# A change to a kernel

A Trainium2 kernel in raw Bass. Each change is traced through the code before it is run; then its result is given, and at the end why.

## The inputs

From the reference program:

~~~python
D_MODEL = 1024
BATCH = 1
SEQ = 128
DEPTH = 1
DEC_BATCH = 1
DEC_SEQ = 512
PAST_LEN = 128
F32 = jnp.float32
GRID_W = 64
EPS = 1e-6
FNET_W = 256
FNET_GROUPS = 4
LRU_W = 256
LRU_BLOCKS = 4
LRU_CONV = 4
LRU_C = 8.0
SC_W = 256
SC_CONV = 3
MLA_HEADS = 8
Q_LORA = 384
KV_LORA = 256
NOPE = 64
ROPE = 32
V_DIM = 64
QK_DIM = NOPE + ROPE
MLA_OUT = MLA_HEADS * V_DIM
N_FREQ = ROPE // 4
ROPE_BASE = 10000.0
ATTN_SCALE = QK_DIM ** -0.5
Q_BLOCK = 128
N_BRANCH = 4
IN_WIDTHS = (FNET_W, LRU_W, LRU_W, SC_W, SC_W, SC_W, Q_LORA, KV_LORA, ROPE)
D_IN = FNET_W + 2 * LRU_W + 3 * SC_W + Q_LORA + KV_LORA + ROPE
N_GROUPS = 4
EXP_PER_GROUP = 8
N_EXPERTS = N_GROUPS * EXP_PER_GROUP
TOP_K = 2
D_EXPERT = 256
kernel_name = 'hybrid_diffusion_prefix_trunk_step'
~~~

The reference program's inputs, by name, type and shape:

~~~text
x_prompt: float32 [1, 128, 1024]
x_sample: float32 [1, 512, 1024]
cache_ckv: float32 [1, 1, 128, 256]
cache_krope: float32 [1, 1, 128, 32]
state_rglru: float32 [1, 1, 2, 256]
c: float32 [1, 1024]
c_ctx: float32 [1024]
norm1_g: float32 [1, 1024]
norm2_g: float32 [1, 1024]
w_ada: float32 [1, 1024, 6144]
b_ada: float32 [1, 6144]
w_in: float32 [1, 1024, 2208]
lru_conv: float32 [1, 4, 256]
lru_wa: float32 [1, 2, 4, 64, 64]
lru_ba: float32 [1, 2, 256]
lru_wx: float32 [1, 2, 4, 64, 64]
lru_bx: float32 [1, 2, 256]
lru_lam: float32 [1, 2, 256]
sc_conv: float32 [1, 3, 256]
g_qa: float32 [1, 384]
w_qb: float32 [1, 384, 8, 96]
g_kva: float32 [1, 256]
w_kvb: float32 [1, 256, 8, 128]
g_qn: float32 [1, 96]
g_kn: float32 [1, 96]
w_pf: float32 [1, 256, 1024]
w_pl: float32 [1, 256, 1024]
w_ps: float32 [1, 256, 1024]
w_pm: float32 [1, 512, 1024]
w_gate: float32 [1, 1024, 4096]
w_out: float32 [1, 1024, 1024]
w_gr: float32 [1, 1024, 4]
b_gr: float32 [1, 4]
w_er: float32 [1, 1024, 32]
b_er: float32 [1, 32]
w1: float32 [1, 32, 1024, 256]
w3: float32 [1, 32, 1024, 256]
w2: float32 [1, 32, 256, 1024]
~~~

## The kernel

This version passes the check below. Parts that the changes do not touch are left out, as marked.

~~~python
from contextlib import ExitStack
import numpy as np
import concourse.bass as bass
from concourse import mybir
P = 128
D = 1024
KD = D // P
NLAT = 512
NCTX = 128
NT = NLAT + NCTX
TT = NT // P
LT = NLAT // P
# ... lines 13 to 16 left out
NOPE, ROPE, VD = 64, 32, 64
QK = NOPE + ROPE
HALF = ROPE // 2
# ... lines 20 to 28 left out
FE = 256
C = 64
PAIRS = NE // 2
XCH = (2 * NT - 1) // C
XBLOCK = 4
NX = P
MAIN = NE * C
# ... lines 36 to 48 left out
RING = 4096
EW = KD * 2 * FE + 2 * D
W13 = KD * 2 * FE
# ... lines 52 to 64 left out
CONST, NCONST = columns([("ident", P), ("tri", P), ("cos", LT * HALF), ("sin", LT * HALF), ("rev4", NG),
                         ("rev8", NE8), ("ebase", NE), ("xio", NX), ("tok", TT), ("cs64", 2 * P),
                         ("dftc", 2 * P)])
ROWS, NROWS = columns([("gk", ROPE), ("gq", ROPE), ("br", LOGITS)])
TINY, NTINY = columns([("ss1", TT), ("ss2", 2 * TT), ("ssq", 2 * TT), ("sskr", KT), ("rs", 16), ("mhalf", 10),
# ... lines 70 to 83 left out
JOB = {n: i for i, (n, _) in enumerate(FRONT)}
def filled_count(name):
    return JOB[name] + 1
def drained_count(n):
    return sum(d for i, (_, d) in enumerate(FRONT[:n + 1]) if i % 4 == n % 4)
# ... lines 89 to 93 left out
USE = {n: (slot, i) for slot, names in enumerate(RING_USES) for i, n in enumerate(names)}
# ... lines 95 to 100 left out
UNITS_E = [(EXPERT[2 * p], EXPERT[2 * p + 1]) for p in range(PAIRS)]
UNITS_E.insert(EXTRA, (None,))
LAST = len(UNITS_E) - 1
STREAM = [(u, e) for u, es in enumerate(UNITS_E) for e in es]
AT = [[i for i, (w, _) in enumerate(STREAM) if w == u] for u in range(LAST + 1)]
TAB_COL = [u if u < EXTRA else PAIRS if u == EXTRA else u - 1 for u in range(LAST + 1)]
NBUF = 6
H_SLOT = (1, 3)
BRANCH = [(0, 2), (2, 4), (4, 6), (6, 10)]
HK, HT = KD // 2, NT // 2
GATE_UNITS = KD // 2 * 4
def build(nc, a, out):
    ctx = ExitStack()
    with ctx:
        def sb(name, n, dt=F32):
            return ctx.enter_context(nc.sbuf_tensor(name, [P, n], dt))
        def sem(name):
            return ctx.enter_context(nc.semaphore(name))
        def view(t, at, *shape):
# ... lines 120 to 123 left out
            return v.rearrange(f"p ({' '.join(names)}) -> p {' '.join(names)}",
                               **{x: s for x, s in zip(names[1:], shape[1:])})
        psum = ctx.enter_context(nc.psum_tensor("psum", [P, 4, 1024], F32))
# ... lines 127 to 160 left out
        x_hT_sb = view(r_t, 4 * FE, 2, C)
        x_gate = view(r_t, 4 * FE + 2 * C, FE)
# ... lines 163 to 201 left out
        wexp = [[x[:, 0:W13], x[:, W13:EW]] for x in (r_a, r_c, r_w, r_ys, r_bv)]
        wexp.append([r_h[:, 0:W13], r_h[:, W13:W13 + D], r_ys[:, EW:EW + D]])
        x_wexp = r_bv[:, 0:EW]
        x_rows = xg[:, (LAST - 1) % 2, :]
        slot_g2 = [sqbuf[:, 0:512], r_d[:, 2 * D:2 * D + 512]]
        col_hot = view(r_t, 0, 2, TT, PAIRS, 3)
        xgT = [view(r_ckv, 0, KD, P), view(r_lru, 0, KD, P)]
        x_xgT = view(r_ckv, D, KD, C)
# ... lines 210 to 213 left out
        consts = sb("consts", NCONST)
        rows = sb("rows", NROWS)
# ... lines 216 to 252 left out
        def const(name):
            return consts[:, CONST[name][0]:CONST[name][1]]
        def row(name):
            return rows[:, ROWS[name][0]:ROWS[name][1]]
        def tiny(name, i=0, n=None):
            lo, hi = TINY[name]
            return tinys[:, lo + i:(lo + i + n) if n else hi]
# ... lines 260 to 264 left out
        ident, tri = const("ident"), const("tri")
        rank_of = consts[:, CONST["cos"][0]:CONST["sin"][1]]
# ... lines 267 to 276 left out
        table_d = nc.dram_tensor("table_scratch", [2 * (TCOLS - PAIRS) + XBLOCK, C, 3], I32, kind="Internal").ap()
        loaded = {n: sem("loaded_" + n) for n in ("cond", "cols", "x0", "x1", "consts", "rows", "lruw", "cache", "wr", "wkv",
# ... lines 279 to 297 left out
        s_gtanh = sem("gelu_tanh")
        s_fin = sem("fin_ready")
        s_ysc = sem("ys_conv")
        s_ys = sem("ys_ready")
        s_gelu = sem("gelu_ready")
        s_yl = sem("yl_ready")
        s_ssq = sem("qkv_squares")
        s_rq = sem("qkv_rstd")
        s_qn = sem("qkv_normed")
        s_krr = sem("kr_rotated")
        s_ksq = sem("kr_squares")
        s_kss = sem("head_squares")
        s_krs = sem("head_sums")
        s_hr = sem("head_rstd")
        s_qrope = sem("q_tails_turned")
        s_tok = sem("tokbuf_ready")
        s_rowsT = sem("rowsT_ready")
        s_rowsd = sem("rows_stored")
        s_S = sem("scores_filled")
        s_nmx = sem("max_ready")
        s_prob = sem("probs_ready")
        s_T = sem("probT_filled")
        s_pT = sem("probT_ready")
        s_V = sem("pv_filled")
        s_ri = sem("sum_inverted")
        s_bc = sem("inverse_spread")
        s_bcd = sem("inverse_taken")
        s_oTd = sem("oT_ready")
        s_h1m = sem("h1_mixed")
        s_wm = sem("weights_mixed")
        s_P = sem("gate_product")
        s_keep = sem("product_kept")
        s_gadd = sem("gate_summed")
        s_gth = sem("gate_ready")
        s_R = sem("branch_filled")
        s_mrg = sem("branch_taken")
        s_add = sem("branch_added")
        s_mdone = sem("merged_ready")
        s_wo = sem("wout_filled")
        s_x1 = sem("x1_ready")
        s_sq2 = sem("x1_squares")
        s_var = sem("variance_ready")
        s_r2 = sem("rstd2_ready")
        s_h2 = sem("h2_ready")
        s_h2d = [sem("h2_early_stored"), sem("h2_late_stored")]
        s_ht = sem("x1T_filled")
        s_htd = sem("x1T_ready")
        s_lg = sem("logit_halves_filled")
        s_lgd = sem("logits_taken")
        s_wb = sem("shift_diagonal_ready")
        s_wr = sem("router_weights_ready")
        s_ract = sem("router_exp")
        s_rexp = sem("router_exp_in")
        s_onehot = sem("onehot_ready")
        s_cum = sem("counts_ready")
        s_pre = sem("prefix_filled")
        s_cnt = sem("totals_filled")
        s_cntd = sem("totals_taken")
        s_slot = sem("slots_ready")
        s_sel = sem("selectors_ready")
        s_tabf = sem("table_filled")
        s_tab = sem("table_ready")
        s_xsel = sem("overflow_selectors_ready")
# ... lines 361 to 367 stand in the diff
        s_g2 = sem("slot_g2_ready")
        xg_loaded = [sem(f"xg_loaded{i}") for i in range(2)]
        s_xT = sem("xgT_filled")
        s_xTd = sem("xgT_ready")
        s_A = sem("hidden_filled")
        s_eth = sem("expert_tanh")
        s_e1 = sem("expert_gated")
        s_hid = sem("hidden_ready")
        s_hf = sem("hiddenT_filled")
        s_hT = sem("hiddenT_ready")
        s_Y = sem("y_filled")
        s_yd = sem("y_scaled")
        y_stored = sem("y_added")
        s_out = sem("outputs_stored")
        x_idx, x_w, x_in = sem("x_index"), sem("x_weights"), sem("x_tokens")
        x_T, x_Td, x_A, x_th, x_g, x_h = (sem("x_filledT"), sem("x_readyT"), sem("x_hidden"), sem("x_tanh"),
                                          sem("x_gated"), sem("x_hidden_ready"))
        x_hf, x_hT = sem("x_hiddenT_filled"), sem("x_hiddenT_ready")
        x_pause, x_go = sem("x_paused"), sem("x_chunk_may_start")
        x_g2 = sem("x_slot_g2")
        x_Y, x_yd, x_st = sem("x_yfilled"), sem("x_ytaken"), sem("x_stored")
        act_step, dve_step, pool_step = sem("act_step"), sem("dve_step"), sem("pool_step")
        def stepper(eng, s):
            n = [0]
            def step(ins):
                n[0] += 1
                ins.then_inc(s, 1)
                eng.wait_ge(s, n[0])
            return step
        def take(eng, name):
            eng.wait_ge(filled, filled_count(name))
            return psum[:, JOB[name] % 4, :]
        def drain(name):
            return drained[JOB[name] % 4]
        def wait_drained(eng, *names):
            for name in names:
                eng.wait_ge(drain(name), drained_count(JOB[name]))
        def take_T(eng, i, copy):
            (h, t), p = UNITS[i], i // PER_PAIR
            if p >= 2:
                eng.wait_ge(s_V, p - 1)
            if t < LT:
                return copy(probT[p % 2][:, h % 2, t, :], psum[:, 2, 0:NT])
            return copy(probT_ctx[p % 2][:, h % 2, :], psum[:, 2, 0:NCTX])
        def ring_wait(eng, name):
            slot, i = USE[name]
            eng.wait_ge(ring_loaded[slot], 16 * (i + 1))
            return wring[slot]
        def gate_bank(u, n):
            at = (7 * u + n) % 4
            return psum[:, at // 2, at % 2 * 512:at % 2 * 512 + HT]
        def overflow(eng, n_x, body):
            with eng.If(n_x > 1):
                with eng.Fori(0, (XCH + XBLOCK - 2) // XBLOCK) as o:
                    with eng.If(o * XBLOCK + 1 < n_x):
                        with eng.Fori(0, XBLOCK) as i:
                            with eng.If(o * XBLOCK + (i + 1) < n_x):
                                body(o * XBLOCK + i + 1)
        block = ctx.enter_context(nc.Block())
        @block.sync
        def _(sp):
            def load(name, dst, src):
                sp.dma_start(dst, src).then_inc(loaded[name], 16)
            def ring_free(name):
                slot, i = USE[name]
                if i:
                    before = RING_USES[slot][i - 1]
                    sp.wait_ge(filled, filled_count(LAST_JOB.get(before, before.replace("ada", "ar"))))
            def ring(name, src):
                ring_free(name)
                slot, _ = USE[name]
                sp.dma_start(wring[slot][:, 0:src.shape[1]], src).then_inc(ring_loaded[slot], 16)
            x_dram = a["x"].rearrange("(t p) d -> p t d", p=P)
            sp.sem_inc(x_go, 1)
            load("cond", cond, a["cond"].rearrange("p (k n) -> p k n", n=2))
            load("cols", cols[:, :], a["cols"])
            load("x0", xtok[:, 0:3, :], x_dram[:, 0:3, :])
            load("x1", xtok[:, 3:TT, :], x_dram[:, 3:TT, :])
            ring("ada0", a["w_ada"][0])
            load("consts", consts[:, :], a["consts"])
            ring("ada2", a["w_ada"][2])
            ring("ada1", a["w_ada"][1])
            ring("ada3", a["w_ada"][3])
            ring("win0", a["w_in"][0])
            load("lruw", lruw, a["lruw"].rearrange("p (k n) -> p k n", k=8))
            sp.wait_ge(filled, filled_count(f"xt{KD - 1}"))
            ring("ada4", a["w_ada"][4])
            ring("win1", a["w_in"][1])
            ring("ada5", a["w_ada"][5])
            load("rows", rows[:, :], a["rows"])
            load("cache", ckvT[:, :, NT:KEYS], a["ckv_cache"].rearrange("p (k n) -> p k n", k=2))
            load("cache", kr_tok[:, TT, :], a["kr_cache"])
            load("wr", w_r, a["w_r"].rearrange("p (k n) -> p k n", k=KD))
            ring("ada6", a["w_ada"][6])
            ring("win2", a["w_in"][2])
            ring("ada7", a["w_ada"][7])
            ring("dft", a["dft"])
            for i in range(8, ADA_CHUNKS):
                ring(f"ada{i}", a["w_ada"][i])
            ring("qkvA", a["w_qkv"][0])
            ring("qkvB", a["w_qkv"][1])
            ring("wq", a["w_q"])
            sp.wait_ge(s_yl, 2)
            load("wkv", wkv, a["w_kv"].rearrange("p (k n) -> p k n", k=2))
            def gate_unit(u):
                i, b = divmod(u, 4)
                lo, hi = BRANCH[b]
                slot = r_w[:, u % 2 * RING:u % 2 * RING + 3 * D]
                for j in range(2):
                    sp.dma_start(slot[:, j * D:(j + 1) * D], a["w_gate"][2 * i + j, :, b * D:(b + 1) * D]) \
                        .then_inc(unit_loaded[u % 2], 16)
                    sp.dma_start(slot[:, 2 * D + j * (hi - lo) * P:2 * D + (j + 1) * (hi - lo) * P],
                                 a["w_br"][2 * i + j, :, lo * P:hi * P]).then_inc(unit_loaded[u % 2], 16)
            sp.wait_ge(s_fin, 4)
            sp.dma_start(out["rglru"], tiny("fin")).then_inc(s_out, 16)
            wait_drained(sp, "ct4")
            sp.dma_start(out["krope"], kr_tok[:, LT, :]).then_inc(s_out, 16)
            sp.dma_start(out["ckv"].rearrange("p (k t) -> p k t", k=2), ckvT[:, :, NLAT:NT]).then_inc(s_out, 16)
            sp.wait_ge(s_rowsT, 1)
            sp.dma_start(rows_d.rearrange("i (k p) -> (i k) p", p=P), rowsT[0:8 * KD, :]).then_inc(s_rowsd, 16)
            sp.wait_ge(s_V, 3)
# ... lines 489 to 499 stand in the diff
                width = 2 * D // len(homes)
                for n in range(len(homes)) if parts is None else parts:
                    cut = slice(W13 + n * width, W13 + (n + 1) * width)
# ... lines 503 to 510 stand in the diff
                gate_unit(u)
            sp.wait_ge(s_wm, 4 * GATE_UNITS)
            for i, done in enumerate((7 * (GATE_UNITS - 1) + 5, 7 * GATE_UNITS)):
                sp.wait_ge(s_P, done)
                sp.dma_start(wring[i], a["w_out"][i]).then_inc(ring_loaded[i], 16)
            sp.wait_ge(s_mdone, GATE_UNITS)
            sp.wait_ge(s_rowsd, 16)
            load("xres", x1, x_dram)
            for i, (n, dst) in enumerate((("g1r", g1_row), ("m2r", a2_row), ("m2r", b2_row), ("g2r", g2_row))):
                load(n, dst, rows_d[2 * i:2 * i + 2, :].partition_broadcast(P))
# ... lines 521 to 539 stand in the diff
                sp.dma_start(table_d[0:2 * XCOLS].rearrange("(c h) r k -> h r c k", h=2)[h], tab[h * C:(h + 1) * C, PAIRS:TCOLS, :]) \
                    .then_inc(s_over, 16)
            sp.wait_ge(s_slot, 1)
            e_x = sp.value_load(xinfo[0:1, 0:1], min_val=0, max_val=NE - 1)
            n_x = sp.value_load(xinfo[0:1, XCH:XCH + 1], min_val=1, max_val=XCH)
            AFTER = [[i + NBUF for i in AT[u] if i + NBUF < len(STREAM)] for u in range(LAST + 1)]
# ... lines 546 to 553 stand in the diff
                        load_w2(i)
            def load_chunk(x):
                sp.wait_ge(x_go, x)
                sp.wait_ge(s_over, 32)
                e = sp.value_load(xinfo[0:1, bass.ds(x, 1)], min_val=0, max_val=NE - 1)
                sp.dma_start(xtab[0:C, :], table_d[bass.ds(x, 1), :, :].rearrange("a p k -> (a p) k")) \
                    .then_inc(x_idx, 16)
                sp.dma_start(x_wexp, a["w_e"][bass.ds(e, 1), :, :].rearrange("a p n -> (a p) n")).then_inc(x_w, 16)
            sp.wait_ge(s_Y, LAST)
            overflow(sp, n_x, load_chunk)
            sp.wait_ge(y_stored, 16 * (LAST + 1))
            sp.wait_ge(s_x1d, 16 * TT)
            sp.wait_ge(s_out, 16 * 3)
        @block.tensor
        def _(pe):
            mm, flip = nc.tensor.matmul, nc.tensor.transpose
            def begin(name):
                n = JOB[name]
                if n >= 4:
                    pe.wait_ge(drained[n % 4], drained_count(n - 4))
                return psum[:, n % 4, :]
            def both(o, w, x, **flags):
                mm(o[:, 0:NLAT], w, x[:, 0:NLAT], **flags)
                return mm(o[:, NLAT:NT], w, x[:, NLAT:NT], **flags)
            def modulation(ch):
                w = ring_wait(pe, f"ada{ch}").rearrange("p (k n) -> p k n", k=KD)
                o = begin(f"ar{ch}")
                for kk in range(2):
                    for j in range(4):
                        ins = mm(o[32 * j:32 * (j + 1), 0:512], scond32[:, 2 * j + kk, :], w[:, 2 * j + kk, :],
                                 start=(kk == 0), stop=(kk == 1))
                ins.then_inc(filled, 1)
            def modulation_T(name, chunks):
                o = begin(name)
                wait_drained(pe, *[f"ar{ch}" for ch in chunks])
                for i, ch in enumerate(chunks):
                    for m in range(4):
                        at = ch % 8 * 512 + m * P
                        ins = flip(o[:, (4 * i + m) * P:(4 * i + m + 1) * P], adarow[:, at:at + P], ident)
                ins.then_inc(filled, 1)
            def tokens_T(k):
                o = begin(f"xt{k}")
                for t in range(TT):
                    ins = flip(o[:, t * P:(t + 1) * P], xtok[:, t, k * P:(k + 1) * P], ident)
                ins.then_inc(filled, 1)
            pe.wait_ge(s_scond, 1)
            modulation(0)
            modulation(2)
            pe.wait_ge(loaded["consts"], 16)
            modulation_T("ada_a0", (0, 2))
            pe.wait_ge(s_xhat, TT)
            for k in range(4):
                tokens_T(k)
            modulation(1)
            modulation(3)
            tokens_T(4)
            tokens_T(5)
            modulation_T("ada_a1", (1, 3))
            tokens_T(6)
            tokens_T(7)
            def wide_z(name):
                i = Z_NAMES.index(name)
                w = ring_wait(pe, f"win{i // 4}").rearrange("p (j k n) -> p j k n", j=4, k=KD)
# ... lines 617 to 651 left out
            for t in range(TT):
                o = begin(f"fa{t}")
                for j in range(2):
                    ins = mm(o[:, j * 256:(j + 1) * 256], uf[:, j, t * P:(t + 1) * P], const("cs64"),
# ... lines 656 to 660 left out
            wc = const("dftc").rearrange("p (s n) -> p s n", s=2)
            for j in range(2):
                o = begin(f"fy{j}")
                for t in range(LT):
                    for s in range(2):
                        mm(o[:, 0:NLAT], af[:, t, j * 256 + s * P:j * 256 + (s + 1) * P], w[:, t, s, :],
                           start=(t == 0 and s == 0), stop=(t == LT - 1 and s == 1))
                for s in range(2):
                    ins = mm(o[:, NLAT:NT], af[:, LT, j * 256 + s * P:j * 256 + (s + 1) * P], wc[:, s, :],
                             start=(s == 0), stop=(s == 1))
                ins.then_inc(filled, 1)
            def qkv(t):
                o = begin(f"qkv{t}")
                for k in range(KD):
                    w = ring_wait(pe, "qkvA" if k < 4 else "qkvB")[:, (k % 4) * QKV:(k % 4 + 1) * QKV]
                    x = h1T[:, k, t * P:(t + 1) * P]
                    mm(o[:, 0:512], x, w[:, 0:512], start=(k == 0), stop=(k == KD - 1))
                    ins = mm(o[:, 512:QKV], x, w[:, 512:QKV], start=(k == 0), stop=(k == KD - 1))
                ins.then_inc(filled, 1)
            def latents_T(t):
                o = begin(f"ct{t}")
                pe.wait_ge(s_qn, t + 1)
                for i in range(CT):
                    ins = flip(o[:, i * P:(i + 1) * P], qkv_tok[:, t, i * P:(i + 1) * P], ident)
# ... lines 685 to 692 left out
            def keys_values(t):
# ... lines 694 to 700 left out
                for k in range(2):
                    for n in range(2):
                        ins = mm(o[:, n * 512:(n + 1) * 512], ckvT[:, k, t * P:(t + 1) * P],
                                 w[:, k, n * 512:(n + 1) * 512], start=(k == 0), stop=(k == 1))
                ins.then_inc(filled, 1)
            def queries(t):
                o = begin(f"q{t}")
                w = ring_wait(pe, "wq")[:, 0:3 * H * QK].rearrange("p (k n) -> p k n", k=3)
                for k in range(3):
                    x = qcT[:, k, t * P:(t + 1) * P]
                    mm(o[:, 0:512], x, w[:, k, 0:512], start=(k == 0), stop=(k == 2))
                    ins = mm(o[:, 512:H * QK], x, w[:, k, 512:H * QK], start=(k == 0), stop=(k == 2))
                ins.then_inc(filled, 1)
            def heads_T(name, n):
                o = begin(name)
                pe.wait_ge(s_tok, n + 1)
                for h in range(H):
                    ins = flip(o[0:QK, h * P:(h + 1) * P], tokbuf[:, n % 2, h, :], ident)
# ... lines 719 to 721 left out
            for t in range(1, KT):
                keys_values(t)
                heads_T(f"kt{t - 1}", t - 1)
                if t == 4:
                    o = begin("rt")
                    pe.wait_ge(s_mod1, 3)
                    flip(o[0:8 * KD, 0:P], rowsrc.rearrange("p i k -> p (i k)"), ident).then_inc(filled, 1)
                    o = begin("wb")
                    pe.wait_ge(loaded["wr"], 16)
                    for k in range(KD):
                        ins = mm(o[0:LOGITS, 0:2], w_r[:, k, :], rowsrc[:, 4:6, k], start=(k == 0), stop=(k == KD - 1))
# ... lines 733 to 735 left out
            mm(o[:, 0:2 * LOGITS], ones[0:LOGITS, :], shift_diag.rearrange("p i n -> p (i n)"), start=True, stop=True) \
# ... lines 737 to 745 left out
            def scores(i):
# ... lines 747 to 750 left out
                if t < LT:
                    mm(o[:, 0:NLAT], q, kT[0:QK, h, 0:NLAT], start=True, stop=True)
                    ins = mm(o[:, NLAT:NT], q, kT[0:QK, h, NT:KEYS], start=True, stop=True)
                else:
                    ins = mm(o[:, 0:NCTX], q, kT[0:QK, h, NLAT:NT], start=True, stop=True)
                ins.then_inc(s_S, 1)
            def probabilities_T(i):
# ... lines 758 to 763 left out
                for j in range(n):
                    ins = flip(psum[:, 2, j * P:(j + 1) * P], prob[i % 3][:, j * P:(j + 1) * P], ident)
                ins.then_inc(s_T, 1)
            def values(p):
# ... lines 768 to 770 left out
                for j, kt in enumerate((0, 1, 2, 3, 5)):
                    for i in range(2):
                        at = (2 * p + i) * VD
                        mm(psum[i * VD:(i + 1) * VD, 3, 0:NLAT], v_sb[:, kt, at:at + VD],
                           probT[p % 2][:, i, :, j * P:(j + 1) * P], start=(j == 0), stop=(j == LT))
                for i in range(2):
                    at = (2 * p + i) * VD
                    ins = mm(psum[i * VD:(i + 1) * VD, 3, NLAT:NT], v_sb[:, LT, at:at + VD], probT_ctx[p % 2][:, i, :],
                             start=True, stop=True)
                ins.then_inc(s_V, 1)
            def inverse(p, taken):
                pe.wait_ge(s_ri, p + 1)
                pe.wait_ge(s_pT, taken)
                for t in range(TT):
                    for i in range(2):
                        w = rinv[:, p % 2, t, i:i + 1].broadcast_to([P, VD])
                        ins = mm(psum[i * VD:(i + 1) * VD, 2, t * P:(t + 1) * P], w, ident, start=True, stop=True)
# ... lines 788 to 803 left out
            lo_t, hi_t = slice(0, HT), slice(HT, NT)
            def gate_product(u, n, w, x):
                for k in range(HK):
                    ins = mm(gate_bank(u, n), w[:, k, :], x[:, k, :], start=(k == 0), stop=(k == HK - 1))
                ins.then_inc(s_P, 1)
            pe.wait_ge(s_h1m, 4)
            low, high = h1T[:, 0:HK, :], h1T[:, HK:KD, :]
            for u in range(GATE_UNITS):
                lo, hi = BRANCH[u % 4]
# ... lines 813 to 815 left out
                wb = view(r_w, at + 2 * D, 2, hi - lo, P)
                def branch(j):
                    if u:
                        pe.wait_ge(s_mrg, 4 * u)
                    for n, part in enumerate((lo_t, hi_t)):
                        for kk in range(lo, hi):
                            ins = mm(psum[:, 2 + j, n * 512:n * 512 + HT], wb[:, j, kk - lo, :], inputs[kk][:, part],
                                     start=(kk == lo), stop=(kk == hi - 1))
# ... lines 824 to 826 left out
                gate_product(u, 0, w[:, 0, 0], low[:, :, lo_t])
                if u:
                    pe.wait_ge(s_gadd, 7 * (u - 1) + 5)
                gate_product(u, 1, w[:, 0, 1], high[:, :, lo_t])
# ... lines 831 to 837 left out
                gate_product(u, 3, w_mix[2], low[:, :, hi_t])
# ... lines 839 to 846 left out
                gate_product(u, 6, w_mix[3], high[:, :, hi_t])
            def out_bank(t, n):
                return psum[:, 1 if t == 1 else 0, n * 512:(n + 1) * 512]
            def output(t, n, ks):
                for k in ks:
                    w = ring_wait(pe, "woutA" if k < 4 else "woutB")
                    ins = mm(out_bank(t, n), merged[:, k, t * P:(t + 1) * P],
# ... lines 854 to 856 left out
            def x1_T(t, h):
# ... lines 858 to 860 left out
                for k in range(KD // 2):
                    at = h * 512 + k * P
                    ins = flip(psum[:, 3, at:at + P], x1[:, t, at:at + P], ident)
                ins.then_inc(s_ht, 1)
            def logits(t, h):
# ... lines 866 to 869 left out
                for k in range(KD // 2):
                    ins = mm(psum[:, 2, t % 2 * 512:t % 2 * 512 + LOGITS], xT[h][:, k, :], w_rm[t // LT][h][:, k, :],
                             start=(h == 0 and k == 0), stop=(h == 1 and k == KD // 2 - 1))
                ins.then_inc(s_lg, 1)
            def counts_ahead(t):
                pe.wait_ge(s_cum, t + 1)
                mm(psum[:, 1, t * NE:(t + 1) * NE], ones[:, :], part("cum", t), start=True, stop=False)
            def prefix(t):
                pe.wait_ge(s_onehot, t + 1)
                mm(psum[:, 1, t * NE:(t + 1) * NE], tri, part("msum", t), start=False, stop=True).then_inc(s_pre, 1)
            def table(t):
                pe.wait_ge(s_sel, t + 1)
                for i in range(2):
                    ins = mm(psum[:, 1, 512:512 + 3 * PAIRS], part_hot[t][:, i, :],
# ... lines 884 to 893 left out
            x1_T(0, 0)
            x1_T(0, 1)
            output(1, 1, range(4, 8))
            logits(0, 0)
            logits(0, 1)
            pe.wait_ge(s_x1, 1)
            output(2, 0, (0, 1))
            x1_T(1, 0)
            x1_T(1, 1)
            output(2, 0, (2, 3))
            logits(1, 0)
            logits(1, 1)
            output(2, 0, range(4, 8))
            pe.wait_ge(s_x1, 2)
            output(2, 1, (0, 1))
            x1_T(2, 0)
            output(2, 1, (2, 3))
            logits(2, 0)
            counts_ahead(0)
            prefix(0)
            output(2, 1, range(4, 8))
            table(0)
            pe.wait_ge(s_x1, 5)
            output(3, 0, (0, 1))
            x1_T(2, 1)
            output(3, 0, (2, 3))
            logits(2, 1)
            counts_ahead(1)
            prefix(1)
            output(3, 0, range(4, 8))
            table(1)
            pe.wait_ge(s_x1, 6)
            output(3, 1, (0, 1))
            x1_T(3, 0)
            output(3, 1, (2, 3))
            logits(3, 0)
            output(3, 1, range(4, 8))
            counts_ahead(2)
            prefix(2)
            pe.wait_ge(s_x1, 7)
            output(4, 0, (0, 1))
            x1_T(3, 1)
            output(4, 0, (2, 3))
            logits(3, 1)
            table(2)
            output(4, 0, range(4, 8))
            pe.wait_ge(s_x1, 8)
            output(4, 1, (0, 1))
            x1_T(4, 0)
            output(4, 1, (2, 3))
            logits(4, 0)
            counts_ahead(3)
            prefix(3)
            output(4, 1, range(4, 8))
            table(3)
            x1_T(4, 1)
            counts_ahead(4)
            logits(4, 1)
            prefix(4)
            table(4).then_inc(s_tabf, 1)
            pe.wait_ge(s_cum, TT + 1)
            mm(psum[:, 1, TT * NE:(TT + 1) * NE], ones[:, :], part("cum", TT), start=True, stop=True).then_inc(s_cnt, 1)
            def rows_T(x):
# ... lines 957 to 964 stand in the diff
                return ins
            def hidden_T(slot, x):
                for f in range(2):
                    ins = flip(psum[:, slot, 512 + f * P:512 + (f + 1) * P], x[:, f * P:(f + 1) * P], ident)
                return ins
            def project(halves):
                for n in range(2):
                    for f in range(2):
                        for lo, homes, hid in halves:
                            w = homes[f] if len(homes) == 2 else homes[0][:, f * D:(f + 1) * D]
                            ins = mm(psum[lo:lo + C, 2, n * 512:(n + 1) * 512], hid[:, f, :],
                                     w[:, n * 512:(n + 1) * 512], start=(f == 0), stop=(f == 1))
                return ins
            def pair_T(p):
# ... lines 979 to 989 stand in the diff
            pair_T(1)
            pe.wait_ge(s_xsel, 1)
            for j in range(2 * TT):
                ins = mm(psum[:, 2, 512:512 + 3 * XCOLS], x_part_hot[:, j, :],
                         r3("xcol", 3 * XCOLS)[:, j, :], start=(j == 0), stop=(j == 2 * TT - 1))
            ins.then_inc(s_xtabf, 1)
            for u in range(LAST + 1):
                if u < LAST:
                    hidden_of(u + 1)
                if u + 2 <= LAST:
                    pe.wait_ge(s_xTd, u + 2)
                    pair_T(u + 2)
                pe.wait_ge(s_hid, u + 1)
                hidden_T(H_SLOT[u % 2], gate_e[:, u % 2, :]).then_inc(s_hf, 1)
                for i in AT[u]:
                    n = len(wexp[i % NBUF]) - 1
                    pe.wait_ge(w2_loaded[i % NBUF], 16 * n * (i // NBUF + 1))
                if u:
                    pe.wait_ge(s_yd, u)
                pe.wait_ge(s_hT, u + 1)
                project([(lo, wexp[i % NBUF][1:], hT[:, u % 2, :, lo:lo + C]) for lo, i in zip((0, C), AT[u])]) \
                    .then_inc(s_Y, 1)
                if u != LAST - 1:
                    continue
                pe.wait_ge(s_yd, LAST)
                pe.wait_ge(s_slot, 1)
                n_x = pe.value_load(xinfo[0:1, XCH:XCH + 1], min_val=1, max_val=XCH)
                def chunk(x):
                    pe.wait_ge(x_in, x * 16)
                    rows_T(x_rows).then_inc(x_T, 1)
                    pe.wait_ge(x_Td, x)
                    pe.wait_ge(x_w, x * 16)
                    hidden(3, [(0, x_wexp, x_xgT)]).then_inc(x_A, 1)
                    pe.wait_ge(x_h, x)
                    hidden_T(3, x_gate).then_inc(x_hf, 1)
                    pe.wait_ge(x_hT, x)
                    project([(0, [x_wexp[:, W13:EW]], x_hT_sb)]).then_inc(x_Y, 1)
                    pe.wait_ge(x_yd, x)
                overflow(pe, n_x, chunk)
        @block.scalar
        def _(act):
            step = stepper(act, act_step)
            A = nc.scalar.activation
            act.wait_ge(loaded["cond"], 16)
            A(scond, cond, ACT.Tanh, scale=0.5).then_inc(s_aact, 1)
            act.wait_ge(s_lam, 1)
            A(tiny("lr"), tiny("lm"), ACT.Exp, scale=-1.0).then_inc(s_aact, 1)
            act.wait_ge(loaded["x0"], 16)
            for t in range(TT):
                if t == 3:
                    act.wait_ge(loaded["x1"], 16)
                if t:
                    act.wait_ge(s_sq1, t)
                A(sqx, xtok[:, t, :], ACT.Square, scale=D ** -0.5, accum_out=tiny("ss1", t, 1)).then_inc(s_sq1, 1)
            def take_rows(ch):
                A(adarow[:, ch % 8 * 512:ch % 8 * 512 + 512], take(act, f"ar{ch}")[:, 0:512], ACT.Copy) \
                    .then_inc(drain(f"ar{ch}"), 1)
            def modulate(k):
                o = take(act, f"xt{k}")
                A(h1T[:, k, 0:NLAT], o[:, 0:NLAT], ACT.Identity, bias=ada[:, k, 0:1], scale=mod1[:, k, 0:1])
                A(h1T[:, k, NLAT:NT], o[:, NLAT:NT], ACT.Identity, bias=ada[:, k, 1:2],
                  scale=mod1[:, k, 1:2]).then_inc(drain(f"xt{k}"), 1)
            take_rows(0)
            take_rows(2)
            act.wait_ge(s_mod1, 1)
            modulate(0)
            modulate(2)
            take_rows(1)
            take_rows(3)
            act.wait_ge(s_mod1, 2)
            modulate(4)
            modulate(6)
            def copy_z(n):
                o = take(act, n)
                kind, j = n[:-1], int(n[-1])
                if kind == "xl":
                    A(xl_pad[:, j, XLAT:XLAT + NLAT], o[:, 0:NLAT], ACT.Copy)
                    A(xl_pad[:, j, XCTX:XCTX + NCTX], o[:, NLAT:NT], ACT.Copy).then_inc(drain(n), 1)
# ... lines 1068 to 1247 left out
            def take_pair_T(p):
                act.wait_ge(s_xT, p + 1)
                A(xgT[p % 2], psum[:, 0, :].rearrange("p (k n) -> p k n", k=KD), ACT.Copy).then_inc(s_xTd, 1)
            def hidden_act(u):
                act.wait_ge(s_A, u + 1)
                A(gate_e[:, u % 2, :], psum[:, H_SLOT[u % 2], 0:FE], ACT.Tanh, scale=0.5).then_inc(s_eth, 1)
# ... lines 1254 to 1258 left out
            for p in range(LAST + 1):
                if p < LAST:
                    hidden_act(p + 1)
                if p + 2 <= LAST:
# ... lines 1263 to 1268 left out
                if p != LAST - 1:
# ... lines 1270 to 1272 left out
                def chunk(x):
                    act.wait_ge(x_T, x)
                    A(x_xgT, psum[:, 0, :].rearrange("p (k n) -> p k n", k=KD)[:, :, 0:C], ACT.Copy) \
                        .then_inc(x_Td, 1)
                    act.wait_ge(x_A, x)
                    A(x_gate[0:C, :], psum[0:C, 3, 0:FE], ACT.Tanh, scale=0.5).then_inc(x_th, 1)
# ... lines 1279 to 1282 left out
        def _(dve):
# ... lines 1284 to 1318 left out
            dve.wait_ge(loaded["consts"], 16)
# ... lines 1320 to 1470 left out
            def take_rows():
# ... lines 1472 to 1478 left out
                v.tensor_scalar(shift_diag[:, 0, :], ident[0:LOGITS, 0:LOGITS], shift_col[:, 0:1], None, ALU.mult)
                v.tensor_scalar(shift_diag[:, 1, :], ident[0:LOGITS, 0:LOGITS], shift_col[:, 1:2], None, ALU.mult) \
                    .then_inc(s_wb, 1)
            def take_shift():
                o = take(dve, "wc")
                dve.wait_ge(loaded["rows"], 16)
# ... lines 1485 to 1564 left out
            for u in range(GATE_UNITS):
                i, b = divmod(u, 4)
                def merge(n):
                    j, half = QUADS[n]
                    part = slice(half * HT, (half + 1) * HT)
# ... lines 1570 to 1574 left out
                def gather_branch(n):
                    j, half = QUADS[n]
                    part = slice(half * HT, (half + 1) * HT)
# ... lines 1578 to 1612 left out
            def residual(t, h):
                k, n = t // LT, slice(h * 512, (h + 1) * 512)
# ... lines 1615 to 1683 left out
            step(v.tensor_scalar(r("rank_m"), rank_of, float(C), TAKEN - C, ALU.is_ge, ALU.mult))
# ... lines 1685 to 1730 left out
            step(v.scalar_tensor_tensor(out=over9, in0=spread(xio[:, 1:10], 1, NE), scalar=float(C),
# ... lines 1732 to 1735 left out
            step(v.tensor_scalar(r("db"), r("db"), float(C), -float(C), ALU.mult, ALU.add))
            step(v.tensor_scalar(r("t3"), r("pre"), float(C), AWAY, ALU.is_lt, ALU.mult))
# ... lines 1738 to 1763 left out
            def hidden_dve(u):
                o, x = psum[:, H_SLOT[u % 2], :], gate_e[:, u % 2, :]
# ... lines 1766 to 1771 left out
            for p in range(LAST + 1):
                if p < LAST:
                    hidden_dve(p + 1)
                dve.wait_ge(s_hf, p + 1)
                v.tensor_copy(hT[:, p % 2, :, :], psum[:, H_SLOT[p % 2], 512:512 + 2 * P]
# ... lines 1777 to 1790 left out
                if p != LAST - 1:
# ... lines 1792 to 1794 left out
                def chunk(x):
                    dve.wait_ge(x_th, x)
                    v.scalar_tensor_tensor(out=x_gate[0:C, :], in0=x_gate[0:C, :], scalar=1.0,
                                           in1=psum[0:C, 3, 0:FE], op0=ALU.add, op1=ALU.mult).then_inc(x_g, 1)
                    dve.wait_ge(x_g, x)
                    v.tensor_tensor(x_gate[0:C, :], x_gate[0:C, :], psum[0:C, 3, FE:2 * FE], ALU.mult) \
                        .then_inc(x_h, 1)
                    dve.wait_ge(x_hf, x)
                    v.tensor_copy(x_hT_sb, psum[:, 3, 512:512 + 2 * P]
                                  .rearrange("p (f n) -> p f n", f=2)[:, :, 0:C]).then_inc(x_hT, 1)
                    for n in range(2):
                        ins = v.tensor_scalar(slot_g2[n][0:C, :], g2_row[0:C, 0, n * 512:(n + 1) * 512],
                                              x_wt[0:C, 0:1], None, ALU.mult)
                    ins.then_inc(x_g2, 1)
                    dve.wait_ge(x_g2, 2 * x - 1)
                    for n in range(2):
                        ins = v.scalar_tensor_tensor(out=slot_g2[n][0:C, :],
                                                     in0=g2_row[0:C, 1, n * 512:(n + 1) * 512],
                                                     scalar=x_wt[0:C, 1:2], in1=slot_g2[n][0:C, :], op0=ALU.mult,
# ... lines 1814 to 1817 left out
                    for n in range(2):
                        ins = v.tensor_tensor(x_rows[0:C, n * 512:(n + 1) * 512],
                                              psum[0:C, 2, n * 512:(n + 1) * 512], slot_g2[n][0:C, :], ALU.mult)
# ... lines 1821 to 1823 left out
        def _(pool):
# ... lines 1825 to 1835 left out
            pool.wait_ge(loaded["rows"], 16)
            pool.wait_ge(loaded["consts"], 16)
            cos, sin = (const(n).rearrange("p (t n) -> p t n", n=HALF) for n in ("cos", "sin"))
            first, second = slice(0, HALF), slice(HALF, ROPE)
# ... lines 1840 to 1863 left out
            halves = (kr_rot[:, 0:LT, 0:HALF], kr_rot[:, 0:LT, HALF:ROPE])
            rotate(halves, halves, cos, sin, None,
# ... lines 1866 to 1886 left out
            low, high = h1T[:, 0:HK, :], h1T[:, HK:KD, :]
            lo_t, hi_t = slice(0, HT), slice(HT, NT)
            g.tensor_tensor(h1_mix[:, 0], low[:, :, hi_t], low[:, :, lo_t], ALU.subtract).then_inc(s_h1m, 1)
            pool.wait_ge(s_h1m, 1)
            g.tensor_tensor(h1_mix[:, 1], high[:, :, hi_t], h1_mix[:, 0], ALU.subtract).then_inc(s_h1m, 1)
            pool.wait_ge(s_h1m, 2)
            g.tensor_tensor(h1_mix[:, 2], high[:, :, lo_t], h1_mix[:, 1], ALU.subtract).then_inc(s_h1m, 1)
            g.tensor_tensor(low[:, :, hi_t], high[:, :, hi_t], low[:, :, hi_t], ALU.subtract).then_inc(s_h1m, 1)
            pool.wait_ge(s_out, 16 * 3)
            pool.wait_ge(filled, filled_count("wb"))
            for c in range(2):
                for h in range(2):
                    k = slice(h * KD // 2, (h + 1) * KD // 2)
# ... lines 1900 to 1919 left out
            def gather(dst, idx, done):
                pool.indirect_dma_start(dst, None, h2_d, bass.IndirectOffsetOnAxis(ap=idx, axis=0),
                                        bounds_check=NT - 1, oob_is_err=False).then_inc(done, 16)
            def scatter(src, idx, done):
                pool.indirect_dma_start(out["y"], bass.IndirectOffsetOnAxis(ap=idx, axis=0), src, None,
                                        bounds_check=NT - 1, oob_is_err=False, compute_op=ALU.add).then_inc(done, 16)
            def rows_of(u):
                return C if u == EXTRA else P
# ... lines 1928 to 1940 left out
            for u in range(LAST + 1):
# ... lines 1942 to 1949 left out
            put_rows(LAST - 2)
            put_rows(LAST - 1)
# ... lines 1952 to 1954 left out
            pool.wait_ge(y_stored, 16 * LAST)
            def chunk(x):
# ... lines 1957 to 1959 left out
                gather(x_rows[0:C, :], xtab[0:C, 0:1], x_in)
# ... lines 1961 to 1963 left out
                scatter(x_rows[0:C, :], xtab[0:C, 0:1], x_st)
# ... lines 1965 to 1968 left out
            put_rows(LAST)
def _tiles(w, n):
    k = w.shape[0] // P
    return w.reshape(k, P, -1).transpose(1, 0, 2).reshape(P, -1) if n is None else \
# ... lines 1973 to 1975 left out
def _constants():
# ... lines 1977 to 1985 left out
    parts = {
        "ident": np.eye(P), "tri": np.triu(np.ones((P, P)), 1), "cos": np.cos(ang), "sin": np.sin(ang),
        "rev4": one * np.arange(NG, 0, -1), "rev8": one * np.arange(NE8, 0, -1), "ebase": one * np.arange(NE) * C,
        "xio": one * np.arange(NX), "tok": np.arange(NT).reshape(TT, P).T,
        "cs64": np.concatenate([np.kron(two, np.cos(c64)), np.kron(two, np.sin(c64))], axis=1),
        "dftc": np.concatenate([np.cos(dc), -np.sin(dc)], axis=1) / np.sqrt(NCTX * 64.0),
    }
    consts = np.concatenate([parts[k] for k in CONST], axis=1).astype(np.float32)
# ... lines 1994 to 1996 left out
    return consts, dft
def kernel(x_prompt, x_sample, cache_ckv, cache_krope, state_rglru, c, c_ctx,
# ... lines 1999 to 2005 left out
    consts, dft = _constants()
# ... lines 2007 to 2029 left out
    arrays = {
# ... lines 2031 to 2033 left out
        "rows": np.tile(cat([vrows[k] for k in ROWS]), (P, 1)),
        "consts": consts, "dft": dft,
# ... lines 2036 to 2047 left out
        "w_e": cat([w13, w2t], axis=2),
# ... lines 2049 to 2051 left out
    ins, given = {}, {}
# ... lines 2053 to 2055 left out
        ins[name] = nc.dram_tensor(f"in_{name}", list(v.shape), F32, kind="ExternalInput").ap()
# ... lines 2057 to 2063 left out
~~~

## The check

Each version is built for the chip and then run in the instruction-level simulator with its race detector on. The run must end, and the outputs must be finite and agree with the reference within bounds. A version can fail by a data race, a semaphore race, a deadlock, NaN or inf, wrong values, a read of memory that it has not written, or a refusal by the build. The simulator fills memory that was never written with NaN and refuses most reads of bytes that still belong to an earlier tile.

## Change 1, to the kernel above

~~~diff
--- before.py
+++ after.py
@@ -361,7 +361,7 @@
         s_xtabf = sem("overflow_table_filled")
         s_xtab = sem("overflow_table_ready")
         s_over = sem("overflow_stored")
-        w13_loaded = [sem(f"w13_loaded{i}") for i in range(NBUF)]
+        w13_loaded = [[sem(f"w13_{h}_loaded{i}") for h in ("low", "high")] for i in range(3)]
         w2_loaded = [sem(f"w2_loaded{i}") for i in range(NBUF)]
         s_x1d = sem("x1_stored")
         s_gl = sem("slot_g2_begun")
@@ -489,11 +489,14 @@
             for u in range(2):
                 gate_unit(u)
             sp.wait_ge(s_oTd, 4)
-            def load_w13(i):
-                u, e = STREAM[i]
-                w = (a["w_e"][bass.ds(e_x, 1), :, 0:W13].rearrange("a p n -> (a p) n") if e is None
-                     else a["w_e"][e, :, 0:W13])
-                sp.dma_start(wexp[i % NBUF][0], w).then_inc(w13_loaded[i % NBUF], 16)
+            def load_w13(experts):
+                for h in range(2):
+                    rows = slice(h * W13 // 2, (h + 1) * W13 // 2)
+                    for i in experts:
+                        u, e = STREAM[i]
+                        w = (a["w_e"][bass.ds(e_x, 1), :, rows].rearrange("a p n -> (a p) n") if e is None
+                             else a["w_e"][e, :, rows])
+                        sp.dma_start(wexp[i % NBUF][0][:, rows], w).then_inc(w13_loaded[u % 3][h], 16)
             def load_w2(i, parts=None):
                 u, e = STREAM[i]
                 homes = wexp[i % NBUF][1:]
@@ -503,8 +506,8 @@
                     w = (a["w_e"][bass.ds(e_x, 1), :, cut].rearrange("a p n -> (a p) n") if e is None
                          else a["w_e"][e, :, cut])
                     sp.dma_start(homes[n], w).then_inc(w2_loaded[i % NBUF], 16)
+            load_w13((0, 1))
             for e in range(2):
-                load_w13(e)
                 load_w2(e)
             for u in range(2, GATE_UNITS):
                 sp.wait_ge(s_P, 7 * (u - 1))
@@ -521,19 +524,19 @@
             for t in range(TT):
                 if t == TT - 1:
                     sp.wait_ge(s_wo, 2 * TT)
-                    load_w13(2)
+                    load_w13((2,))
                     load_w2(2)
                 sp.wait_ge(s_h2, t + 1)
                 sp.dma_start(h2_d[t * P:(t + 1) * P, :], h2[t]).then_inc(s_h2d[t >= H2_EARLY], 16)
                 sp.dma_start(out["y"][t * P:(t + 1) * P, :], x1[:, t, :]).then_inc(s_x1d, 16)
-            load_w13(3)
+            load_w13((3,))
             load_w2(3)
             sp.wait_ge(s_h2d[1], 16 * (TT - H2_EARLY))
-            load_w13(4)
+            load_w13((4,))
             load_w2(4)
             sp.wait_ge(s_x1d, 16 * TT)
             sp.wait_ge(s_ht, 2 * TT)
-            load_w13(5)
+            load_w13((5,))
             load_w2(5)
             sp.wait_ge(s_xtab, 2)
             for h in range(2):
@@ -546,8 +549,7 @@
             for u in range(LAST + 1):
                 if AFTER[u]:
                     sp.wait_ge(s_A, u + 1)
-                for i in AFTER[u]:
-                    load_w13(i)
+                load_w13(AFTER[u])
                 if u and AFTER[u - 1]:
                     sp.wait_ge(s_Y, u)
                     for i in AFTER[u - 1]:
@@ -957,8 +959,8 @@
                 for k in range(KD):
                     ins = flip(psum[:, 0, k * P:(k + 1) * P], x[:, k * P:(k + 1) * P], ident)
                 return ins
-            def hidden(slot, halves):
-                for k in range(KD):
+            def hidden(slot, halves, ks=range(KD)):
+                for k in ks:
                     for lo, w, xT in halves:
                         ins = mm(psum[lo:lo + C, slot, 0:2 * FE], xT[:, k, :], w[:, k * 2 * FE:(k + 1) * 2 * FE],
                                  start=(k == 0), stop=(k == KD - 1))
@@ -979,11 +981,12 @@
                 pe.wait_ge(xg_loaded[p % 2], 16 * (p // 2 + 1))
                 rows_T(xg[:, p % 2, :]).then_inc(s_xT, 1)
             def hidden_of(u):
-                for i in AT[u]:
-                    pe.wait_ge(w13_loaded[i % NBUF], 16 * (i // NBUF + 1))
+                halves = [(lo, wexp[i % NBUF][0], xgT[u % 2][:, :, lo:lo + C]) for lo, i in zip((0, C), AT[u])]
                 pe.wait_ge(s_xTd, u + 1)
-                hidden(H_SLOT[u % 2], [(lo, wexp[i % NBUF][0], xgT[u % 2][:, :, lo:lo + C])
-                                       for lo, i in zip((0, C), AT[u])]).then_inc(s_A, 1)
+                for h in range(2):
+                    pe.wait_ge(w13_loaded[u % 3][h], 16 * sum(len(AT[w]) for w in range(u % 3, u + 1, 3)))
+                    ins = hidden(H_SLOT[u % 2], halves, range(h * KD // 2, (h + 1) * KD // 2))
+                ins.then_inc(s_A, 1)
             pair_T(0)
             pe.wait_ge(s_cntd, 2)
             hidden_of(0)
~~~

### Trace

1. Hunks in order.
 - Semaphores: `w13_loaded`, six entries one per buffer, becomes three pairs, indexed `[u % 3][h]`.
 - SP `load_w13`: takes a list of experts, sends columns `0:W13/2` of each, then the upper halves, into `wexp[i % NBUF][0][:, rows]`.
 - SP prologue: one call for experts 0 and 1, placed before their w2 loads.
 - SP loads 2, 3, 4, 5: one-element tuples, same places.
 - SP streaming loop: `load_w13(AFTER[u])`.
 - PE `hidden`: gains `ks`.
 - PE `hidden_of`: waits `s_xTd`, then per half waits `w13_loaded[u % 3][h]` and runs four k values; one `s_A` increment.

2. Column cuts. `W13 = KD * 2 * FE` = 8*512 = 4096. `rows` is 0:2048 for h=0 and 2048:4096 for h=1. `hidden` reads `w[:, k*512:(k+1)*512]`, so k 0..3 reads 0:2048 and k 4..7 reads 2048:4096. Both sides have 2048 columns in the DRAM and SBUF operands. The writer of every byte is the half whose semaphore is waited on, provided the count means what it says.

3. PSUM flags. Does splitting the k loop break accumulation? `start=(k == 0)` fires only in the first call and `stop=(k == KD - 1)` only in the second, because `ks` keeps absolute values. Partitions 0..63 and 64..127 are different quadrants, so one half's start does not clear the other's bits, as the Trainium skill's PSUM page states for zero regions per bank and quadrant. PE issues nothing between the two calls. `ins` is the last k=7 matmul and matmuls complete in program order, so `s_A` still covers all of them. The overflow chunk calls `hidden` with the default range. Closed.

4. Unit layout. `N_EXPERTS` is 32, so PAIRS = 16, and one single-item unit is inserted: LAST = 16, units 0..16, 33 stream items. Call the index of the single unit E (its value is on a line left out). For u < E, AT[u] = [2u, 2u+1]. AT[E] = [2E]. For u > E, AT[u] = [2u-1, 2u]. Bounds on E from printed lines: items 0..5 are loaded before `e_x` exists, and a None item uses `e_x`, so 2E >= 6 and E >= 3. `TAB_COL` has an `else u - 1` arm for units after EXTRA, which indicates that E is below LAST.

5. Prologue counts. Items 0, 1 are unit 0, pair 0; items 2, 3 unit 1, pair 1; items 4, 5 unit 2, pair 2. With E >= 3 each has two items. hidden_of(0) waits 16*2 = 32 on both halves of pair 0; hidden_of(1) waits 32 on pair 1; hidden_of(2) 32 on pair 2. All increments are required together, so no part count can pass early. Each h has its own semaphore, so low and high loads do not mix.

6. Ordinary reuse. `AFTER[0]` = [6, 7], unit 3 if E > 3. SP waits `s_A >= 1`, which PE gives after both waits of hidden_of(0). Increments for unit 3 on pair 0 therefore follow the waits for unit 0. hidden_of(3) needs 16*(2+2) = 64. Closed for trips where AFTER[u] lies wholly in unit u+3.

7. The shift at the single unit. Does AFTER[u] always lie in unit u+3? `AFTER = [[i + NBUF for i in AT[u] ...` advances by six items, not by three units. For u = E-3, AT = [2E-6, 2E-5], so AFTER = [2E, 2E+1]. Item 2E is unit E, pair E%3 = (E-3)%3: good. Item 2E+1 is unit E+1, pair (E+1)%3 = (E-2)%3. That is the pair on which hidden_of(E-2) waits.

8. Order of that increment. SP issues item 2E+1 after `sp.wait_ge(s_A, E-2)`, which says hidden_of(E-3) has finished. hidden_of(E-2) would signal `s_A` = E-1, and SP has not waited for that. The other SP wait in that trip is `s_Y >= E-3`, which comes after `load_w13` and is on an older unit. So 16 increments on `w13_loaded[(E-2) % 3][h]` can be in flight while PE waits there for unit E-2.

9. Concrete numbers, taking E = 8 as an illustration. hidden_of(6) waits on pair 0 for 16*(2+2+2) = 96: units 0, 3, 6. Items 12, 13 supply 64 to 96, issued in trip u=3 after `s_A >= 4`. In trip u=5 SP waits `s_A >= 6`, then loads items 16 (unit 8, pair 2) and 17 (unit 9, pair 0). hidden_of(6) has not necessarily passed its wait. If item 13's low half is still incomplete and item 17's low half has contributed, 64 + 16 + 16 = 96 can be met without item 13.

10. Could FIFO order on SP save it? Items 12, 13 were issued two trips before item 17. The Trainium skill's DMA page says completion is not FIFO per issuing engine, and that two DMAs in flight sharing one semaphore can fill each other's count. No wait elsewhere shows items 12, 13 landed: hidden_of(5), the source of `s_A` 6, waits on pair 2 and `s_xTd` only, neither of which covers item 13. The suspicion stands.

11. Further trips. u = E-2: AFTER = [2E+2, 2E+3], where 2E+3 is unit E+2, pair (E-1)%3, issued before hidden_of(E-1) must have passed. u = E-1: 2E+5 is unit E+3, pair E%3, before hidden_of(E). These apply when such items exist. u = E gives [2E+6], unit E+3, realigned. The old code indexed by `i % NBUF`, so item i+6 was always released by the unit reading item i; the new index drops that tie.

12. Other failures. Buffer overwrite: item 2E+1 writes buffer (2E-5)%6, read by hidden_of(E-3), which is done; no memory overlap arises there. Deadlock: each wait's total equals the items of units in that residue up to u, all issued by then; no cycle. The semaphore count stays at six. If the early count were exploited, a data race on the weights would follow, but the root is the unordered increment against the wait, present on every run that has E below LAST.

13. Weighing: the first fault met is the shared `w13_loaded[u % 3][h]` at hidden_of(E-2), with item 2E+1's increment unordered against the wait. A semaphore race is forecast. The residual doubt is the unprinted value of EXTRA.

Verdict before the run: it fails with a semaphore race (chance of passing: 7 in 100).

### Result

The version failed with a semaphore race.

~~~text
SemaphoreRace: PE (I-3267) waits for semaphore $206 w13_low_loaded0 >= 96, which can be met by SP (I-281) (incremented it to 80), SP (I-282) (incremented it to 96) and also by SP (I-282) (incremented it to 96), SP (I-303) (incremented it to 112): on hardware the wait may pass after either.
~~~

## Trying a fix

Steps 7 to 10 found this. PE's wait of 96 on `w13_low_loaded0` is unit 6's. SP I-281 and I-282 are its own loads, and I-303, reaching 112, is unit 9's early item, which fits E = 8. `AFTER[u]` must release exactly unit u+3, without adding semaphores.

~~~diff
--- before.py
+++ after.py
@@ -546,5 +546,5 @@
             e_x = sp.value_load(xinfo[0:1, 0:1], min_val=0, max_val=NE - 1)
             n_x = sp.value_load(xinfo[0:1, XCH:XCH + 1], min_val=1, max_val=XCH)
-            AFTER = [[i + NBUF for i in AT[u] if i + NBUF < len(STREAM)] for u in range(LAST + 1)]
+            AFTER = [AT[u + 3] if u + 3 <= LAST else [] for u in range(LAST + 1)]
             for u in range(LAST + 1):
                 if AFTER[u]:
~~~

Every increment for unit u+3 now follows `s_A >= u + 1`, hence both half waits of unit u on that pair. Items 2E+1, 2E+3 and 2E+5 go one trip later, after their buffers' readers; their w2 loads move likewise. Units 0 to 2 keep their early loads, the totals and semaphore count stay, and each load still precedes its consumer without a cycle. The remaining risk is a fault in left-out lines. Chance of passing: 93 in 100.

The patched version passed the check.

The run confirms that releasing by unit closes the race and exposes no second fault; the patched version was not run on a chip. The patch is a cure and keeps the halves and all six semaphores. It gives up one trip of lead for items 17, 19 and 21 (with E = 8) and for their w2 loads. Indexing the semaphores in `load_w13` and `hidden_of` by buffer again, as before the change, is another place to mend; with six semaphores it gives up the separate waits for the halves.

## Why change 1 failed

The rule that decides the case is in the message: a wait must not be reachable by different increments. An increment that a wait did not count is safe when it is ordered after that wait, or after the increments that the wait counted. Before the change `w13_loaded[i % NBUF]` did this, because item i + 6 was sent only after the unit that waits for item i had signalled `s_A`. On a chip PE could multiply by weights that have not landed; not run.

The trace in hindsight. The forecast before the run was right, and by the real cause. Steps 7 to 10 decided it; step 9 worked out semaphore pair 0 and the value 96. Its example leaves out item 13, while the message's second set lacks I-281, likely item 12; the fault is the same.

Step 3 is loose in "PE issues nothing between the two calls": `pe.wait_ge(w13_loaded[u % 3][h], ...)` for h = 1 stands between them. No matmul does, so the accumulation argument holds.

Step 9 took E = 8 as an illustration because EXTRA's line is left out. The result fits that value and bears on the doubt of step 13. The further cases of step 11 are not in the message; the patched version, which releases unit u + 3 in trip u, closes them as well.

To carry over. When load semaphores are regrouped from buffers to units, check each load against every earlier wait on its new semaphore, above all where a unit of another size shifts the items against the units. What the load is ordered after must show either that this wait has passed or that the increments which it counts have arrived.
